# A change to a kernel

A Trainium2 kernel in raw Bass. Each change is traced through the code before it is run; then its result is given, and at the end why.

## The inputs

From the reference program:

~~~python
D_MODEL = 1024
BATCH = 1
SEQ = 128
DEPTH = 2
DEC_BATCH = 1
DEC_SEQ = 256
PAST_LEN = 128
GRID_W = 64
N_MIXERS = 2
N_ATTN_LAYERS = (DEPTH + 1) // 2
N_FOURIER_LAYERS = DEPTH // 2
N_HEADS = 8
HEAD_DIM = 64
V_DIM = 2 * HEAD_DIM
Q_WIDTH = N_HEADS * 2 * HEAD_DIM
K_WIDTH = N_HEADS * 2 * HEAD_DIM
V_WIDTH = N_HEADS * V_DIM
QKV_WIDTH = Q_WIDTH + K_WIDTH + V_WIDTH
ROPE_BASE = 10000.0
Q_BLOCK = 128
N_FOURIER_GROUPS = 8
FOURIER_GROUP_DIM = D_MODEL // N_FOURIER_GROUPS
N_EXPERT_GROUPS = 4
EXPERTS_PER_GROUP = 8
N_EXPERTS = N_EXPERT_GROUPS * EXPERTS_PER_GROUP
D_EXPERT = 256
TOP_K_IN_GROUP = 2
N_MOD = 6
LN_EPS = 1e-5
DEEPNORM_ALPHA = (2.0 * DEPTH) ** 0.25
DEEPNORM_BETA = (8.0 * DEPTH) ** -0.25
kernel_name = "hybrid_diffattn_fnet_hmoe_diffusion_step"
_drawn_inputs = setup_inputs
def setup_inputs(seed: int = 0) -> dict:
    key = jax.random.key(seed)
    ks = jax.random.split(key, 24)
    f32 = jnp.float32
    d = D_MODEL
    def nrm(k, shape, scale):
        return jax.random.normal(k, shape, f32) * scale
    return {
        "x_prompt": nrm(ks[0], (BATCH, SEQ, d), 1.0),
        "x_sample": nrm(ks[1], (DEC_BATCH, DEC_SEQ, d), 1.0),
        "cache_k": nrm(ks[2], (DEC_BATCH, N_ATTN_LAYERS, PAST_LEN, N_HEADS, 2 * HEAD_DIM), 1.0),
        "cache_v": nrm(ks[3], (DEC_BATCH, N_ATTN_LAYERS, PAST_LEN, N_HEADS, V_DIM), 1.0),
        "c": nrm(ks[4], (DEC_BATCH, d), 1.0),
        "c_ctx": nrm(ks[5], (d,), 1.0),
        "w_ada": nrm(ks[6], (DEPTH, d, N_MOD * d), d ** -0.5),
        "b_ada": nrm(ks[7], (DEPTH, N_MOD * d), 0.02),
        "ln_gain": 1.0 + nrm(ks[8], (DEPTH, 2, d), 0.02),
        "ln_bias": nrm(ks[9], (DEPTH, 2, d), 0.02),
        "w_qkv": nrm(ks[10], (N_ATTN_LAYERS, d, QKV_WIDTH), d ** -0.5),
        "w_attn_out": nrm(ks[11], (N_ATTN_LAYERS, V_WIDTH, d), V_WIDTH ** -0.5 * DEEPNORM_BETA),
        "lambda_q1": nrm(ks[12], (N_ATTN_LAYERS, HEAD_DIM), 0.1),
        "lambda_k1": nrm(ks[13], (N_ATTN_LAYERS, HEAD_DIM), 0.1),
        "lambda_q2": nrm(ks[14], (N_ATTN_LAYERS, HEAD_DIM), 0.1),
        "lambda_k2": nrm(ks[15], (N_ATTN_LAYERS, HEAD_DIM), 0.1),
        "subln_gain": 1.0 + nrm(ks[16], (N_ATTN_LAYERS, V_DIM), 0.02),
        "w_fourier_out": nrm(ks[17], (N_FOURIER_LAYERS, d, d), d ** -0.5 * DEEPNORM_BETA),
        "w_router_group": nrm(ks[18], (DEPTH, d, N_EXPERT_GROUPS), d ** -0.5),
        "w_router_expert": nrm(ks[19], (DEPTH, d, N_EXPERTS), d ** -0.5),
        "w_expert_gate": nrm(ks[20], (DEPTH, N_EXPERTS, d, D_EXPERT), d ** -0.5),
        "w_expert_up": nrm(ks[21], (DEPTH, N_EXPERTS, d, D_EXPERT), d ** -0.5),
        "w_expert_down": nrm(ks[22], (DEPTH, N_EXPERTS, D_EXPERT, d), D_EXPERT ** -0.5 * DEEPNORM_BETA),
    }
def setup_inputs(seed=0):
    import zlib
    import numpy as np
    out = dict(_drawn_inputs(seed))
    spreads = {}
    factors = {'lambda_q1': 3.578, 'lambda_q2': 8.0, 'lambda_k2': 3.019, 'subln_gain': 5.857}
    for name, (base, spread) in spreads.items():
        noise = np.random.default_rng([zlib.crc32(name.encode()), seed]).standard_normal(out[name].shape)
        drawn = base * np.exp(spread * noise) if base else spread * noise
        out[name] = __import__('jax').numpy.asarray(drawn.astype(out[name].dtype))
    for name, factor in factors.items():
        out[name] = (out[name] * factor).astype(out[name].dtype)
    return out
~~~

## The kernel

This version passes the check below. Parts that the changes do not touch are left out, as marked.

~~~python
import math
from contextlib import ExitStack
import numpy as np
import concourse.bass as bass
from concourse import mybir
F32 = mybir.dt.float32
I32 = mybir.dt.int32
U32 = mybir.dt.uint32
ALU = mybir.AluOpType
ACT = mybir.ActivationFunctionType
AX = mybir.AxisListType.X
P = 128
D = 1024
KC = D // P
TILES = 3
TOK = TILES * P
HEADS = 8
HD = 64
NMOD = 6
GROUPS, PER_GROUP = 4, 8
EXPERTS = GROUPS * PER_GROUP
# ... lines 22 to 25 left out
NLOG = GROUPS + EXPERTS
SLOTS = 4
# ... lines 28 to 31 left out
SCALE = HD ** -0.5
INVALID = 4096
ADA_UNITS = NMOD * D // 512
QK_W = 768
STEPS = 3 * HEADS
UNITS = [("ada", 0, u) for u in range(4)]
# ... lines 38 to 47 left out
AT = {unit: n for n, unit in enumerate(UNITS)}
# ... lines 49 to 62 left out
def constants():
# ... lines 64 to 90 left out
    def dft(n, scale):
# ... lines 92 to 109 left out
        self.hT = sb("hT", [P, KC, TOK])
# ... lines 111 to 116 left out
        self.col = sb("col", [P, 2, 2, 4, 2])
# ... lines 118 to 120 left out
        self.mv = sb("mv", [P, TILES, 2])
# ... lines 122 to 163 left out
        self.L = small(TILES, NLOG)
# ... lines 165 to 176 left out
        self.tmp = view(0, TILES * D).rearrange("p (t n) -> p t n", t=TILES)
        self.U = view(0, TILES * KC * 2 * P).rearrange("p (t g n) -> p t g n", t=TILES, g=KC)
        self.dft = view(24, NDFT)
        self.gates = view(30, 2 * D).rearrange("p (i n) -> p i n", i=2)
        self.gb = view(38, 2 * D).rearrange("p (i n) -> p i n", i=2)
# ... lines 182 to 188 left out
        self.psum = ctx.enter_context(nc.psum_tensor("psum", [P, 8 * 512], F32))
        self.bank = [self.psum[:, 512 * b:512 * b + 512] for b in range(8)]
# ... lines 191 to 196 left out
def build(nc, A):
    ctx = ExitStack()
    with ctx:
        mem = Memory(nc, ctx)
        bank = mem.bank
        ident = mem.const("ident")
        sems = {}
        def sem(name):
            if name not in sems:
                sems[name] = ctx.enter_context(nc.semaphore(name))
            return sems[name]
        y_dram = [nc.dram_tensor(f"y_scratch{l}", (2 * TOK, D), F32).ap() for l in range(2)]
        t_dram = [nc.dram_tensor(f"table_scratch{l}", (PASSES * PAIRS * P, 1), I32).ap() for l in range(2)]
        cond_in, rows_in, router_in, x_in, lam_in, ctx_in, ints_in = (
            sem(n) for n in ("cond_in", "rows_in", "router_in", "x_in", "lam_in", "ctx_in", "ints_in"))
        bias_in, zeroed, table_clear = sem("bias_in"), sem("zeroed"), sem("table_clear")
        landed = [sem(f"slot_landed{i}") for i in range(SLOTS)]
        down_landed = [sem(f"down_landed{i}") for i in range(SLOTS)]
        cond_ps, silu_done = sem("cond_ps"), sem("silu_done")
        ada_ps, ada_done = sem("ada_ps"), sem("ada_done")
        col_ps, col_done = sem("col_ps"), sem("col_done")
        norm_ready = sem("norm_ready")
        t8_ps, t8_act, t8_dve = sem("t8_ps"), sem("t8_act"), sem("t8_dve")
        qkv_ps, qkv_sb, rope_done = sem("qkv_ps"), sem("qkv_sb"), sem("rope_done")
        kv_stored = [sem(f"kv_stored{b}") for b in range(2)]
        qkT_ps, qT_sb, kT_sb = sem("qkT_ps"), sem("qT_sb"), sem("kT_sb")
        score_ps, nb_done, exp_done = sem("score_ps"), sem("nb_done"), sem("exp_done")
        pd_done, pdT_ps, pdT_sb, pv_ps, o_done = (sem(n) for n in ("pd_done", "pdT_ps", "pdT_sb", "pv_ps", "o_done"))
        lam_done, o_raw = sem("lam_done"), sem("o_raw")
        gate_ps, gate_sb = sem("gate_ps"), sem("gate_sb")
        proj_ps, proj_used = sem("proj_ps"), sem("proj_used")
        gb_in, gb_used = sem("gb_in"), sem("gb_used")
        rows_ps = sem("rows_ps")
        turn_ps, turn_lo, turn_hi = sem("turn_ps"), sem("turn_lo"), sem("turn_hi")
        y_scaled = sem("y_scaled")
        logits_ps, route_in, route_out, pos_ps, msum_done = (
            sem(n) for n in ("logits_ps", "route_in", "route_out", "pos_ps", "msum_done"))
# ... lines 234 to 240 stand in the diff
        gate_up_through, down_through = sem("gate_up_through"), sem("down_through")
        dve_chain, act_chain, pool_chain = sem("dve_chain"), sem("act_chain"), sem("pool_chain")
        def moe_sems(tag):
            names = ("place", "sel_first", "sel", "sidx", "gt_ps", "gt_act", "gt_dve", "u_ps", "sil", "act", "at_ps", "at_sb", "d_ps",
                     "o_act", "o_dve", "scattered", "o_free")
            return {n: sem(f"{n}_{tag}") for n in names}
        main = [moe_sems(f"main{l}") for l in range(2)]
        extra = moe_sems("extra")
        def passes(eng, l, S, first, body, start=None):
            eng.wait_ge(words_done, l + 1)
            with eng.Fori(0, 2) as half:
                word = eng.value_load(mem.words[0:1, bass.ds(half, 1)], min_val=0, max_val=(1 << 24) - 1)
                with eng.Fori(0, PAIRS // 4) as it:
                    for b in range(2):
                        n = half * (PAIRS // 2) + it * 2 + b
                        first(n, b, half * (PAIRS // 4) + it)
# ... lines 257 to 262 left out
                            start(n, b)
        further = {}
        block = ctx.enter_context(nc.Block())
# ... lines 266 to 272 stand in the diff
        def wait_used(eng, n):
            kind, l, u = UNITS[n]
            if kind == "ada":
# ... lines 276 to 284 left out
        def wait_turn(eng, use, t):
            eng.wait_ge(turn_lo, TILES * use + t + 1)
            eng.wait_ge(turn_hi, TILES * use + t + 1)
# ... lines 288 to 291 left out
        def _(sp):
            sp.dma_start(mem.rows[:, :], A["k_rows"]).then_inc(rows_in, 16)
            def load_gate_up(slot, l, e):
                for part, name in enumerate(("w_expert_gate", "w_expert_up")):
# ... lines 296 to 301 left out
            def load(n):
# ... lines 303 to 305 left out
                dst, done = mem.unit(n), landed[n % SLOTS]
                if kind == "ada":
                    sp.dma_start(dst[:, 0:KC * 512].rearrange("p (k n) -> p k n", k=KC),
                                 A["w_ada"][l].rearrange("(k p) n -> p k n", p=P)[:, :, 512 * u:512 * u + 512]
                                 ).then_inc(done, 16)
                elif kind == "qkv":
                    w = A["w_qkv"][0].rearrange("(k p) n -> p k n", p=P)
                    for part in range(3):
                        sp.dma_start(dst.rearrange("p (k n) -> p k n", k=KC)[:, :, 256 * part:256 * part + 256],
                                     w[:, :, D * part + 256 * u:D * part + 256 * u + 256]).then_inc(done, 16)
                elif kind == "out":
                    w = A["w_attn_out"][0] if l == 0 else A["w_fourier_out"][0]
                    sp.dma_start(dst[:, 0:KC * 512].rearrange("p (k n) -> p k n", k=KC),
                                 w.rearrange("(k p) n -> p k n", p=P)[:, :, 512 * u:512 * u + 512]
                                 ).then_inc(done, 16)
# ... lines 321 to 326 left out
            for t in range(TILES):
                src = A["x_prompt"][0] if t == 0 else A["x_sample"][0][(t - 1) * P:t * P, :]
                sp.dma_start(mem.x[:, t, :], src).then_inc(x_in, 16)
# ... lines 330 to 359 left out
        def _(pool):
            chain = [0]
            def link(ins):
                chain[0] += 1
                ins.then_inc(pool_chain, 1)
                pool.wait_ge(pool_chain, chain[0])
# ... lines 366 to 402 left out
            def scatter(S, l, col, n, b):
                pool.tensor_copy(mem.sidx[:, b:b + 1], mem.table[:, bass.ds(col, 1)]).then_inc(S["sidx"], 1)
# ... lines 405 to 414 left out
            for l in range(2):
# ... lines 416 to 426 left out
                def first(n, b, it):
# ... lines 428 to 437 left out
        def _(pe):
            count = {"ada": 0}
            def ada(n, to):
                wait_unit(pe, n)
                if count["ada"] >= 2:
                    pe.wait_ge(ada_done, count["ada"] - (1 if to != 3 else 0))
                w = mem.unit(n)[:, 0:KC * 512].rearrange("p (k n) -> p k n", k=KC)
                out = bank[to]
                for k in range(KC):
                    for j in range(4):
                        last = pe.matmul(out[32 * j:32 * j + 32, 0:P], mem.silu[:, k, :],
                                         w[:, k, P * j:P * j + P], start=(k == 0), stop=(k == KC - 1))
                last.then_inc(ada_ps, 1)
                count["ada"] += 1
# ... lines 452 to 455 left out
            def t8(src):
                for k in range(KC):
                    for t in range(TILES):
                        last = pe.transpose(bank[k][:, P * t:P * t + P], src[:, t, P * k:P * k + P], ident)
                    last.then_inc(t8_ps, 1)
            def turn(t, banks):
                for c in range(KC):
                    last = pe.transpose(bank[banks[c // 4]][:, P * (c % 4):P * (c % 4) + P],
                                        mem.h[:, t, P * c:P * c + P], ident)
                    if c % 4 == 3:
                        last.then_inc(turn_ps, 1)
            def spread(l, vec, i, banks):
                for half in range(2):
                    for j in range(4):
                        last = pe.matmul(banks[half][:, P * j:P * j + P],
# ... lines 471 to 478 stand in the diff
                    for k in range(KC):
                        last = pe.matmul(bank[banks[half]], mem.hT[:, k, P * t:P * t + P], w[:, k, :],
                                         start=(k == 0), stop=(k == KC - 1))
                    last.then_inc(proj_ps, 1)
            pe.wait_ge(cond_in, 32)
            pe.wait_ge(rows_in, 16)
            pe.transpose(bank[0][:, 0:2 * KC], mem.cond[:, :], mem.const("ident")[0:2 * KC, 0:2 * KC]).then_inc(cond_ps, 1)
            pe.wait_ge(silu_done, 2)
            for u in range(2):
# ... lines 488 to 494 stand in the diff
            columns(0)
            def qkv_group(u, g):
                n = AT["qkv", 0, u]
                i = 6 * u + g
                t, half = FIRST_TILES[g // 2], g % 2
                if g == 0:
                    wait_unit(pe, n)
                if u == 0:
                    wait_turn(pe, TURN_LN[0], g // 2)
# ... lines 504 to 506 left out
                for k in range(KC):
                    last = pe.matmul(bank[i % 2][:, 0:384], mem.hT[:, k, P * t:P * t + P],
                                     w[:, k, 384 * half:384 * half + 384], start=(k == 0), stop=(k == KC - 1))
                last.then_inc(qkv_ps, 1)
            def head_transposes(head):
# ... lines 512 to 515 left out
                pe.wait_ge(ada_done, count["ada"])
# ... lines 517 to 523 left out
                pe.transpose(bank[4][:, TOK:TOK + P], mem.ctxk[:, P * head:P * head + P], ident).then_inc(qkT_ps, 1)
# ... lines 525 to 578 left out
            pe.wait_ge(ada_done, 22)
# ... lines 580 to 590 left out
            def gate_up(S, n, b, slots, landings):
                pe.wait_ge(S["gt_act"], n + 1)
                pe.wait_ge(S["gt_dve"], n + 1)
                for done, value in landings:
                    pe.wait_ge(done, value)
# ... lines 596 to 608 left out
            def down(S, n, b, slots, landings):
                pe.wait_ge(S["at_sb"], n + 1)
                for done, value in landings:
                    pe.wait_ge(done, value)
# ... lines 613 to 622 left out
            def mlp(l):
                S, base = main[l], MOE_BASE[l]
                def first(n, b, it):
# ... lines 626 to 640 left out
                    down(extra, k, b, slots, [])
                gt(S, 0)
                passes(pe, l, S, first, body)
# ... lines 644 to 676 stand in the diff
                spread(l, 5, 1, (bank[4], bank[5])).then_inc(gate_ps, 1)
                pe.wait_ge(msum_done, l + 1)
                for t in range(TILES):
# ... lines 680 to 687 left out
                pe.wait_ge(gate_sb, 4 * l + 4)
            wait_t8(pe, T8_O)
            mixer_to_experts(0)
            mlp(0)
            columns(1)
# ... lines 693 to 739 stand in the diff
        def _(act):
            def t8_evict(use):
# ... lines 742 to 756 stand in the diff
            def load_norm(idx):
                if idx >= 1:
                    act.wait_ge(gb_used, idx)
                for i, name in enumerate(("ln_gain", "ln_bias")):
                    act.dma_start(mem.gb[:, i, :], A[name][idx // 2, idx % 2].partition_broadcast(P)).then_inc(gb_in, 16)
            for i, src in enumerate((A["c_ctx"].rearrange("(k p) -> k p", p=P),
                                     A["c"].rearrange("b (k p) -> (b k) p", p=P))):
                act.dma_start(mem.cond[KC * i:KC * i + KC, :], src).then_inc(cond_in, 16)
            act.wait_ge(zeroed, 2)
            for i in range(2):
                act.dma_start(mem.m[i:i + 97:32, :, :, :].rearrange("j l u n -> j (l u) n"),
                              A["b_ada"].rearrange("l (u j n) -> j (l u) n", u=ADA_UNITS, j=4)
                              ).then_inc(bias_in, 16)
            for n, name in enumerate(("lambda_q1", "lambda_k1", "lambda_q2", "lambda_k2")):
# ... lines 771 to 783 left out
            act.wait_ge(col_done, 1)
# ... lines 785 to 788 left out
            for u in range(5):
                for s in range(6):
                    g = 6 * (u - 1) + s
                    if u >= 1 and s % 3 == 0:
                        act.wait_ge(qkT_ps, g // 3 + 1)
                        nc.scalar.copy(mem.qT, bank[3][:, 0:TOK]).then_inc(qT_sb, 1)
                    if u >= 1:
                        w = P if g % 3 == 0 else TOK
                        act.wait_ge(nb_done, g + 1)
                        for j in range(2):
                            nc.scalar.activation(mem.p[g % 2][j][:, 0:w], bank[5 + j][:, 0:w], ACT.Exp,
                                                 bias=mem.nb[:, g % 2, j:j + 1], scale=SCALE,
                                                 accum_out=mem.ssum[:, g % 2, j:j + 1]).then_inc(exp_done, 1)
                    if u < 4:
                        i = 6 * u + s
                        t, half = FIRST_TILES[s // 2], s % 2
# ... lines 805 to 808 left out
                        nc.scalar.copy(mem.qkv[u % 2][:, t, 384 * half:384 * half + 384],
                                       bank[i % 2][:, 0:384]).then_inc(qkv_sb, 1)
            t8_evict(T8_O)
            def gt_evict(S, n, b):
                act.wait_ge(S["gt_ps"], n + 1)
                nc.scalar.copy(mem.GT[b][:, 0:4, :], bank[2].rearrange("p (c s) -> p c s", c=4)
# ... lines 815 to 818 left out
            def o_evict(S, n, b):
                act.wait_ge(S["d_ps"], n + 1)
                act.wait_ge(S["o_free"], n + 1)
                nc.scalar.copy(mem.O[b][:, 0:512], bank[5]).then_inc(S["o_act"], 1)
            further[act] = act.alloc_register("further")
            act.reg_mov(further[act], 0)
            act.sem_inc(extra["o_act"], 1)
            def expert_input(l):
                for t in range(TILES):
# ... lines 828 to 834 stand in the diff
                nc.scalar.activation(mem.r3[:, 6], mem.r3[:, 5], ACT.Exp).then_inc(route_out, 1)
                for i in range(2):
                    gate_evict(4 * l + 3 + i, i, (6, 4)[i])
# ... lines 838 to 841 left out
            def mlp(l):
                S = main[l]
                act.sem_inc(S["o_act"], 1)
                def first(n, b, it):
# ... lines 846 to 853 left out
                passes(act, l, S, first, body)
# ... lines 855 to 859 left out
                if l == 0:
                    act.dma_start(mem.dft, A["k_dft"]).then_inc(dft_in, 16)
                for t in range(TILES):
                    act.wait_ge(y_in[t], 16 * (l + 1))
                    nc.scalar.activation(mem.Y[:, t, 0, :], mem.Y[:, t, 0, :], ACT.Copy,
                                         scale=mem.w[:, 0, t:t + 1]).then_inc(y_scaled, 1)
            load_norm(0)
            gate_evict(1, 0, 6)
            gate_evict(2, 1, 4)
# ... lines 869 to 888 stand in the diff
            for t in range(TILES):
                act.wait_ge(x_done, t + 1)
                dst = A["y_prompt"][0] if t == 0 else A["y_sample"][0][(t - 1) * P:t * P, :]
# ... lines 892 to 894 left out
        def _(dve):
# ... lines 896 to 898 left out
            def mark(ins):
                chain[0] += 1
                ins.then_inc(dve_chain, 1)
                return chain[0]
            def link(ins):
                dve.wait_ge(dve_chain, mark(ins))
            def inverse_sqrt(y, tiles=slice(0, TILES)):
                v, t = mem.rs_v[:, tiles], mem.rs_t[:, tiles]
                link(V.tensor_scalar(t.bitcast(I32), v.bitcast(I32), 1, None, ALU.logical_shift_right))
                link(V.tensor_scalar(y.bitcast(I32), t.bitcast(I32), -1.0, float(0x5F3759DF), ALU.mult, ALU.add))
                for _ in range(3):
                    link(V.tensor_tensor(t, y, y, ALU.mult))
                    link(V.scalar_tensor_tensor(out=t, in0=t, scalar=-0.5, in1=v, op0=ALU.mult, op1=ALU.mult))
                    link(V.scalar_tensor_tensor(out=y, in0=t, scalar=1.5, in1=y, op0=ALU.add, op1=ALU.mult))
            def tile_stats(t):
                for i in range(2):
                    last = V.bn_stats(mem.stats[:, t, i, :], mem.x[:, t, 512 * i:512 * i + 512])
                return last
            def finish_stats(last, tiles=range(TILES)):
                part = slice(tiles[0], tiles[-1] + 1)
                link(last)
                for t in tiles:
                    last = V.bn_aggr(mem.mv[:, t, :], mem.stats[:, t, :, :].rearrange("p i n -> p (i n)"))
# ... lines 922 to 935 stand in the diff
                                       scalar=1.0 if u // 2 in (1, 4) else 0.0, in1=src,
                                       op0=ALU.add, op1=ALU.add).then_inc(ada_done, 1)
            def columns(l):
                dve.wait_ge(col_ps, l + 1)
                V.tensor_copy(mem.col[:, :, :, :, :].rearrange("p s u j i -> p (s u j) i"),
                              bank[3].rearrange("p (c r) -> p c r", r=32)[:, :, 0:2]).then_inc(col_done, 1)
            def t8_evict(use):
                for k in range(1, KC, 2):
                    dve.wait_ge(t8_ps, KC * use + k + 1)
                    V.tensor_copy(mem.hT[:, k, :], bank[k][:, 0:TOK]).then_inc(t8_dve, 1)
# ... lines 946 to 952 stand in the diff
                                           mem.col[:, 1, 1, c, i:i + 1], mem.col[:, 0, 1, c, i:i + 1],
                                           ALU.mult, ALU.add)
                last.then_inc(turn_hi, 1)
            dve.wait_ge(x_in, 48)
            for t in range(TILES):
                last = tile_stats(t)
            finish_stats(last)
            normalised()
            dve.wait_ge(bias_in, 16 * 2)
            for u in range(4):
                ada_add(AT["ada", 0, u])
            columns(0)
            dve.wait_ge(col_done, 1)
            for j in range(TILES):
                turn_evict(0, j)
            dve.wait_ge(lam_in, 16 * 5)
            for i in range(2):
                V.tensor_tensor_reduce(out=mem.lamtmp, in0=mem.lam[:, 2 * i, :], in1=mem.lam[:, 2 * i + 1, :],
                                       scale=1.0, scalar=0.0, op0=ALU.mult, op1=ALU.add,
                                       accum_out=mem.lams[:, i:i + 1]).then_inc(lam_prod, 1)
                dve.wait_ge(lam_prod, i + 1)
            link(V.tensor_scalar(mem.gain8[:, :], mem.gain8[:, :], 1.0 - LAM_INIT, None, ALU.mult))
# ... lines 975 to 978 left out
            def maximum(g):
# ... lines 980 to 984 left out
                V.tensor_scalar(mem.nb[:, g % 2, :], mem.mx[:, g % 2, :], -SCALE, None, ALU.mult).then_inc(nb_done, 1)
            def difference(g):
# ... lines 987 to 992 left out
                V.scalar_tensor_tensor(out=p0[:, 0:w], in0=p1[:, 0:w], scalar=mem.ratio[:, g % 2:g % 2 + 1],
                                       in1=p0[:, 0:w], op0=ALU.mult, op1=ALU.add).then_inc(pd_done, 1)
# ... lines 995 to 998 left out
            def head_norm(g):
# ... lines 1000 to 1007 left out
                if t == TILES - 1:
                    link(V.tensor_scalar(mem.rs_v[:, :], mem.ss[:, :], EPS, None, ALU.add))
                    inverse_sqrt(mem.rs_y[:, :])
                    for i in range(TILES):
                        oi = mem.h[:, i, P * head:P * head + P]
                        V.scalar_tensor_tensor(out=oi, in0=oi, scalar=mem.rs_y[:, i:i + 1], in1=mem.gain8[:, :],
                                               op0=ALU.mult, op1=ALU.mult).then_inc(o_done, 1)
            for u in range(5):
                between = [AT[unit] for unit in BETWEEN[u]]
# ... lines 1017 to 1029 left out
                    if u == 4:
                        ada_add(between[s])
                    if g >= 1:
                        head_norm(g - 1)
# ... lines 1034 to 1049 stand in the diff
                    if idx == 3:
                        ins.then_inc(x_done, 1)
# ... lines 1052 to 1073 stand in the diff
                    x, tmp = mem.x[:, t, :], mem.tmp[:, t, :]
                    mean, rstd = mem.mv[:, t, 0:1], mem.rstd[:, t:t + 1]
                    dve.wait_ge(gate_sb, 4 * l + 1 + i)
# ... lines 1077 to 1083 stand in the diff
                                                    in1=tmp[:, part], op0=ALU.mult, op1=ALU.add))
                        last = V.bn_stats(mem.stats[:, t, half, :], x[:, part])
                    finish_stats(last, [t])
                    if t == 0:
                        dve.wait_ge(gb_in, 32 * (2 * l + 1))
                    link(V.scalar_tensor_tensor(out=x, in0=x, scalar=mean, in1=mem.gb[:, 0, :],
                                                op0=ALU.subtract, op1=ALU.mult))
                    shifted = V.scalar_tensor_tensor(out=x, in0=x, scalar=rstd, in1=mem.gb[:, 1, :],
                                                     op0=ALU.mult, op1=ALU.add)
                    if t < TILES - 1:
                        link(shifted)
                    else:
                        shifted.then_inc(gb_used, 1)
                        dve.wait_ge(gb_used, 2 * l + 1)
                    finish_stats(tile_stats(t), [t])
                    dve.wait_ge(rows_ps, 2 * l + 1 + i)
                    link(V.scalar_tensor_tensor(out=tmp, in0=x, scalar=mean, in1=mem.psum[:, 2048:2048 + D],
                                                op0=ALU.subtract, op1=ALU.mult))
                    V.scalar_tensor_tensor(
                        out=mem.h[:, t, :].rearrange("p (c k) -> p k c", c=KC),
                        in0=tmp.rearrange("p (k c) -> p k c", c=KC), scalar=rstd,
                        in1=mem.psum[:, 2048 + D:2048 + 2 * D].rearrange("p (k c) -> p k c", c=KC),
                        op0=ALU.mult, op1=ALU.add).then_inc(norm_ready, 1)
                route(l)
            def first_true(dst, tmp, eq, n, top):
                shape = [P, TILES, n]
                w = mem.const("descend")[:, 8 - n:8].unsqueeze(1)
                link(V.tensor_tensor(tmp, eq, bc(w, shape), ALU.mult))
                link(V.tensor_reduce(top, tmp, AX, ALU.max))
                link(V.tensor_tensor(dst, tmp, bc(top.unsqueeze(2), shape), ALU.is_equal))
# ... lines 1114 to 1120 left out
                                                  scalar=place[:, TILES + t:TILES + t + 1], in1=mem.sel[:, t, :],
                                                  op0=ALU.is_equal, op1=ALU.add)
                last.then_inc(S["sel"], 1)
            def route(l):
# ... lines 1125 to 1131 stand in the diff
                V.tensor_tensor(r12[0], lg, bc(r3[:, 0].unsqueeze(2), s4), ALU.subtract).then_inc(route_in, 1)
                link(V.tensor_tensor(r12[2], lg, bc(r3[:, 0].unsqueeze(2), s4), ALU.is_equal))
                first_true(r12[2], r12[3], r12[2], GROUPS, r3[:, 1])
                group = r12[2]
                link(V.tensor_tensor(mem.r96, le, bc(group.unsqueeze(3), s32), ALU.mult))
# ... lines 1137 to 1140 left out
                link(V.scalar_tensor_tensor(out=r24[4], in0=r24[2], scalar=-3.0e38, in1=r24[0],
                                            op0=ALU.mult, op1=ALU.add))
                link(V.tensor_reduce(r3[:, 4], r24[4], AX, ALU.max))
                V.tensor_tensor(r3[:, 5], r3[:, 4], r3[:, 2], ALU.subtract).then_inc(route_in, 1)
                link(V.tensor_tensor(r24[5], r24[4], bc(r3[:, 4].unsqueeze(2), s8), ALU.is_equal))
                first_true(r24[6], r24[7], r24[5], PER_GROUP, r3[:, 7])
                for k, one in enumerate((r24[2], r24[6])):
                    for g in range(GROUPS):
                        last = V.tensor_tensor(mem.M[k][:, :, PER_GROUP * g:PER_GROUP * g + PER_GROUP], one,
                                               bc(group[:, :, g:g + 1], s8), ALU.mult)
# ... lines 1151 to 1189 left out
            def up_times(S, n, b):
                dve.wait_ge(S["sil"], n + 1)
                V.tensor_tensor(mem.act[b], mem.sil[b], bank[b][:, FE:2 * FE], ALU.mult).then_inc(S["act"], 1)
# ... lines 1193 to 1205 left out
            def mlp(l):
                S = main[l]
                dve.sem_inc(S["o_dve"], 1)
                def first(n, b, it):
# ... lines 1210 to 1217 left out
                def body(n, b, r, k):
# ... lines 1219 to 1224 left out
                    dve.sem_inc(gate_up_through, 1)
                    at_evict(extra, k, b)
                    o_evict(extra, k, b)
# ... lines 1228 to 1234 stand in the diff
                    dve.wait_ge(y_scaled, TILES * l + t + 1)
                    summed[t] = mark(V.scalar_tensor_tensor(out=y[:, t, 0, :], in0=y[:, t, 1, :],
                                                            scalar=mem.w[:, 1, t:t + 1], in1=y[:, t, 0, :],
                                                            op0=ALU.mult, op1=ALU.add))
                def gate(t):
                    dve.wait_ge(dve_chain, summed[t])
                    gated[t] = mark(V.tensor_tensor(y[:, t, 0, :], y[:, t, 0, :],
                                                    mem.gates[:, 0 if t == 0 else 1, :], ALU.mult))
                def onto(t):
                    dve.wait_ge(dve_chain, gated[t])
                    out[t] = mark(V.scalar_tensor_tensor(out=mem.x[:, t, :], in0=mem.x[:, t, :], scalar=ALPHA,
                                                         in1=y[:, t, 0, :], op0=ALU.mult, op1=ALU.add))
# ... lines 1247 to 1289 stand in the diff
_OUTS = [("y_prompt", (1, P, D)), ("y_sample", (1, 2 * P, D)), ("new_cache_k", (1, 1, P, HEADS, 2 * HD)),
         ("new_cache_v", (1, 1, P, HEADS, 2 * HD))]
def kernel(**inputs):
# ... lines 1293 to 1304 left out
~~~

## The check

Each version is built for the chip and then run in the instruction-level simulator with its race detector on. The run must end, and the outputs must be finite and agree with the reference within bounds. A version can fail by a data race, a semaphore race, a deadlock, NaN or inf, wrong values, a read of memory that it has not written, or a refusal by the build. The simulator fills memory that was never written with NaN and refuses most reads of bytes that still belong to an earlier tile.

## Change 1, to the kernel above

~~~diff
--- before.py
+++ after.py
@@ -234,7 +234,7 @@
         slot_done, ids_out, table_in, words_done, mlp_end = (
             sem(n) for n in ("slot_done", "ids_out", "table_in", "words_done", "mlp_end"))
         dft_in, chan_ps, chan_act, chan_dve = sem("dft_in"), sem("chan_ps"), sem("chan_act"), sem("chan_dve")
-        four_ps, four_act, four_dve = sem("four_ps"), sem("four_act"), sem("four_dve")
+        four_ps, four_sb = sem("four_ps"), sem("four_sb")
         y_in = [sem(f"y_in{t}") for t in range(TILES)]
         x_done, out_done, lam_prod = sem("x_done"), sem("out_done"), sem("lam_prod")
         turns = sem("turns")
@@ -266,7 +266,8 @@
         T8_O = 0
         TURN_ROUTE, TURN_LN = [1, 3], [0, 2]
         FIRST_TILES = (1, 2, 0)
-        FIRST_BANKS = ((0, 1), (2, 5), (6, 7))
+        TURN_BANKS = [((0, 1), (2, 5), (6, 7)), ((5, 6), (6, 7), (3, 4))]
+        CHAN_BANKS = (0, 1, 3, 4) + (6, 7, 3, 4) * 2
         def wait_unit(eng, n):
             eng.wait_ge(landed[n % SLOTS], LANDED[n])
         ADA_ORDER = [n for n, unit in enumerate(UNITS) if unit[0] == "ada"]
@@ -471,8 +472,8 @@
                                          mem.const("sel")[:, P * (2 * j + i):P * (2 * j + i) + P],
                                          mem.m[:, l, 2 * vec + half, :], start=True, stop=True)
                 return last
-            def project(l, t, banks):
-                for half in range(2):
+            def project(l, t, banks, halves=(0, 1)):
+                for half in halves:
                     n = AT["out", l, half]
                     wait_unit(pe, n)
                     w = mem.unit(n)[:, 0:KC * 512].rearrange("p (k n) -> p k n", k=KC)
@@ -488,7 +489,7 @@
                 ada(AT["ada", 0, u], 3 + u)
             for j, t in enumerate(FIRST_TILES):
                 pe.wait_ge(norm_ready, t + 1)
-                turn(t, FIRST_BANKS[j])
+                turn(t, TURN_BANKS[0][j])
             for u in range(2, 4):
                 ada(AT["ada", 0, u], 3 + u % 2)
             pe.wait_ge(ada_done, 4)
@@ -644,33 +645,36 @@
                 pe.drain().then_inc(mlp_end, 1)
             def router(l, t):
                 for k in range(KC):
-                    last = pe.matmul(bank[2][:, NLOG * t:NLOG * t + NLOG], mem.hT[:, k, P * t:P * t + P],
+                    last = pe.matmul(bank[0][:, NLOG * t:NLOG * t + NLOG], mem.hT[:, k, P * t:P * t + P],
                                      mem.wr[:, l, k, :], start=(k == 0), stop=(k == KC - 1))
                 return last
             def mixer_to_experts(l):
-                spread(l, 2, 0, (bank[6], bank[7])).then_inc(gate_ps, 1)
+                if l == 0:
+                    spread(l, 2, 0, (bank[6], bank[7])).then_inc(gate_ps, 1)
+                    project(l, 0, (0, 1))
                 spread(l, 2, 1, (bank[4], bank[5])).then_inc(gate_ps, 1)
-                project(l, 0, (0, 1))
                 pe.wait_ge(gate_sb, 4 * l + 2)
                 spread(l, 4, 0, (bank[4], bank[5]))
                 spread(l, 3, 0, (bank[6], bank[7])).then_inc(rows_ps, 1)
                 project(l, 1, (2, 3))
+                pe.wait_ge(proj_used, 6 * l + 2)
+                project(l, 2, (0, 1), (0,))
                 pe.wait_ge(norm_ready, 6 * l + 4)
                 spread(l, 4, 1, (bank[4], bank[5]))
                 spread(l, 3, 1, (bank[6], bank[7])).then_inc(rows_ps, 1)
-                turn(0, (0, 1))
                 pe.wait_ge(proj_used, 6 * l + 4)
-                project(l, 2, (2, 3))
+                turn(0, (2, 3))
+                project(l, 2, (0, 1), (1,))
                 pe.wait_ge(norm_ready, 6 * l + 5)
                 wait_turn(pe, TURN_ROUTE[l], 0)
-                turn(1, (0, 1))
+                turn(1, (2, 3))
                 pe.wait_ge(router_in, 64)
                 pe.wait_ge(proj_used, 6 * (l + 1))
                 router(l, 0)
                 wait_turn(pe, TURN_ROUTE[l], 1)
                 router(l, 1)
                 pe.wait_ge(norm_ready, 6 * l + 6)
-                turn(2, (0, 1))
+                turn(2, (2, 3))
                 spread(l, 5, 0, (bank[6], bank[7])).then_inc(gate_ps, 1)
                 wait_turn(pe, TURN_ROUTE[l], 2)
                 router(l, 2).then_inc(logits_ps, 1)
@@ -693,47 +697,50 @@
             pe.wait_ge(col_done, 2)
             def turn_tile(t):
                 pe.wait_ge(norm_ready, 7 + t)
-                if t >= 1:
-                    wait_turn(pe, TURN_LN[1], t - 1)
-                turn(t, (5, 6))
+                turn(t, TURN_BANKS[1][t])
             def over_channels(t):
                 wait_turn(pe, TURN_LN[1], t)
-                for gp in range(4):
-                    n = 4 * t + gp
-                    if n >= 4:
-                        pe.wait_ge(chan_act if n % 2 == 0 else chan_dve, (n - 4) // 2 + 1)
+                for n in range(4 * t, 4 * t + 4):
+                    if n >= 8:
+                        pe.wait_ge(chan_act if n % 2 == 0 else chan_dve, (n - 8) // 2 + (5 if n % 2 == 0 else 1))
                     for i in range(2):
-                        last = pe.matmul(bank[(0, 1, 3, 4)[n % 4]][:, 256 * i:256 * i + 256],
-                                         mem.hT[:, 2 * gp + i, P * t:P * t + P], mem.dft[:, 0:256],
+                        last = pe.matmul(bank[CHAN_BANKS[n]][:, 256 * i:256 * i + 256],
+                                         mem.hT[:, 2 * (n % 4) + i, P * t:P * t + P], mem.dft[:, 0:256],
                                          start=True, stop=True)
                     last.then_inc(chan_ps, 1)
-            for i in range(2):
-                ada(AT["ada", 1, ADA_UNITS - 2 + i], (2, 7)[i])
+            pos_p = mem.dft[:, 256:512].rearrange("p (s n) -> p s n", s=2)
+            pos_l = mem.dft[:, 512:].rearrange("p (t s n) -> p t s n", t=2, s=2)
             turn_tile(0)
-            turn_tile(1)
             pe.wait_ge(dft_in, 16)
             over_channels(0)
+            pe.wait_ge(chan_act, 4)
+            for g in range(KC):
+                for s in range(2):
+                    last = pe.matmul(bank[(2, 5)[g // 4]][:, P * (g % 4):P * (g % 4) + P],
+                                     mem.U[:, 0, g, P * s:P * s + P], pos_p[:, s, :], start=(s == 0), stop=(s == 1))
+                if g % 4 == 3:
+                    last.then_inc(four_ps, 1)
+            spread(1, 2, 0, (bank[6], bank[7])).then_inc(gate_ps, 1)
+            pe.wait_ge(four_sb, 2)
+            project(1, 0, (0, 1))
+            for i in range(2):
+                ada(AT["ada", 1, ADA_UNITS - 2 + i], (2, 5)[i])
+            pe.wait_ge(gate_sb, 5)
+            turn_tile(1)
             turn_tile(2)
             over_channels(1)
             over_channels(2)
-            pe.wait_ge(chan_act, 2 * TILES)
-            pe.wait_ge(chan_dve, 2 * TILES)
-            pos_p = mem.dft[:, 256:512].rearrange("p (s n) -> p s n", s=2)
-            pos_l = mem.dft[:, 512:].rearrange("p (t s n) -> p t s n", t=2, s=2)
+            pe.wait_ge(chan_act, 8)
+            pe.wait_ge(chan_dve, 4)
+            pe.wait_ge(ada_done, 2 * ADA_UNITS)
             for g in range(KC):
-                out = bank[5 + g % 2]
                 if g >= 2:
-                    pe.wait_ge(four_act if g % 2 == 0 else four_dve, (g - 2) // 2 + 1)
-                for s in range(2):
-                    pe.matmul(out[:, 0:P], mem.U[:, 0, g, P * s:P * s + P], pos_p[:, s, :],
-                              start=(s == 0), stop=(s == 1))
+                    pe.wait_ge(four_sb, g + 1)
                 for i, (t, s) in enumerate(((0, 0), (0, 1), (1, 0), (1, 1))):
-                    last = pe.matmul(out[:, P:TOK], mem.U[:, 1 + t, g, P * s:P * s + P], pos_l[:, t, s, :],
-                                     start=(i == 0), stop=(i == 3))
+                    last = pe.matmul(bank[(2, 5)[g % 2]][:, 0:2 * P], mem.U[:, 1 + t, g, P * s:P * s + P],
+                                     pos_l[:, t, s, :], start=(i == 0), stop=(i == 3))
                 last.then_inc(four_ps, 1)
-            pe.wait_ge(four_act, KC // 2)
-            pe.wait_ge(four_dve, KC // 2)
-            pe.wait_ge(ada_done, 2 * ADA_UNITS)
+            pe.wait_ge(four_sb, KC + 2)
             mixer_to_experts(1)
             mlp(1)
         @block.scalar
@@ -742,15 +749,16 @@
                 for k in range(0, KC, 2):
                     act.wait_ge(t8_ps, KC * use + k + 1)
                     nc.scalar.copy(mem.hT[:, k, :], bank[k][:, 0:TOK]).then_inc(t8_act, 1)
-            def turn_evict(l, j):
+            def turn_evict(l, j, part=0):
                 t = FIRST_TILES[j] if l == 0 else j
                 i = 0 if t == 0 else 1
-                src = bank[FIRST_BANKS[j][0] if l == 0 else 5]
-                act.wait_ge(turn_ps, 2 * (TILES * TURN_LN[l] + j) + 1)
+                src = bank[TURN_BANKS[l][j][part]]
+                act.wait_ge(turn_ps, 2 * (TILES * TURN_LN[l] + j) + part + 1)
                 for c in range(4):
-                    last = nc.scalar.activation(mem.hT[:, c, P * t:P * t + P], src[:, P * c:P * c + P], ACT.Identity,
-                                                bias=mem.col[:, 0, 0, c, i:i + 1], scale=mem.col[:, 1, 0, c, i:i + 1])
-                last.then_inc(turn_lo, 1)
+                    last = nc.scalar.activation(mem.hT[:, 4 * part + c, P * t:P * t + P], src[:, P * c:P * c + P],
+                                                ACT.Identity, bias=mem.col[:, 0, part, c, i:i + 1],
+                                                scale=mem.col[:, 1, part, c, i:i + 1])
+                last.then_inc((turn_lo, turn_hi)[part], 1)
             def gate_evict(n, i, banks):
                 act.wait_ge(gate_ps, n)
                 nc.scalar.copy(mem.gates[:, i, :], mem.psum[:, 512 * banks:512 * banks + D]).then_inc(gate_sb, 1)
@@ -828,7 +836,7 @@
                     for part, done in enumerate((turn_lo, turn_hi)):
                         act.wait_ge(turn_ps, 2 * (TILES * TURN_ROUTE[l] + t) + part + 1)
                         nc.scalar.copy(mem.hT[:, 4 * part:4 * part + 4, P * t:P * t + P],
-                                       bank[part].rearrange("p (c s) -> p c s", c=4)).then_inc(done, 1)
+                                       bank[2 + part].rearrange("p (c s) -> p c s", c=4)).then_inc(done, 1)
                 act.wait_ge(route_in, 2 * l + 1)
                 nc.scalar.activation(mem.r12[1], mem.r12[0], ACT.Exp).then_inc(route_out, 1)
                 act.wait_ge(route_in, 2 * l + 2)
@@ -869,20 +877,27 @@
             expert_input(0)
             mlp(0)
             act.wait_ge(col_done, 2)
-            turn_evict(1, 0)
+            def chan_evict(n):
+                act.wait_ge(chan_ps, n + 1)
+                nc.scalar.copy(mem.U[:, n // 4, 2 * (n % 4):2 * (n % 4) + 2, :],
+                               bank[CHAN_BANKS[n]].rearrange("p (g n) -> p g n", g=2)).then_inc(chan_act, 1)
+            for part in range(2):
+                turn_evict(1, 0, part)
+            for n in range(4):
+                chan_evict(n)
+            for part in range(2):
+                act.wait_ge(four_ps, part + 1)
+                nc.scalar.copy(mem.hT[:, 4 * part:4 * part + 4, 0:P],
+                               bank[(2, 5)[part]].rearrange("p (g n) -> p g n", g=4)).then_inc(four_sb, 1)
+            gate_evict(5, 0, 6)
             turn_evict(1, 1)
-            for n in range(0, 4 * TILES, 2):
-                t, gp = n // 4, n % 4
-                if n == 4:
-                    turn_evict(1, 2)
-                act.wait_ge(chan_ps, n + 1)
-                nc.scalar.copy(mem.U[:, t, 2 * gp:2 * gp + 2, :],
-                               bank[(0, 1, 3, 4)[n % 4]].rearrange("p (g n) -> p g n", g=2)).then_inc(chan_act, 1)
-            for g in range(0, KC, 2):
-                act.wait_ge(four_ps, g + 1)
-                nc.scalar.copy(mem.hT[:, g, :], bank[5 + g % 2][:, 0:TOK]).then_inc(four_act, 1)
+            turn_evict(1, 2)
+            for n in range(4, 4 * TILES, 2):
+                chan_evict(n)
             load_norm(2)
-            gate_evict(5, 0, 6)
+            for g in range(KC):
+                act.wait_ge(four_ps, g + 3)
+                nc.scalar.copy(mem.hT[:, g, P:TOK], bank[(2, 5)[g % 2]][:, 0:2 * P]).then_inc(four_sb, 1)
             gate_evict(6, 1, 4)
             expert_input(1)
             mlp(1)
@@ -922,14 +937,14 @@
                 link(last)
                 link(V.tensor_scalar(mem.rs_v[:, part], mem.mv[:, part, 1], EPS, None, ALU.add))
                 inverse_sqrt(mem.rstd[:, part], part)
-            def normalised():
-                for t in range(TILES):
+            def normalised(tiles=range(TILES)):
+                for t in tiles:
                     V.tensor_scalar(mem.h[:, t, :], mem.x[:, t, :], mem.mv[:, t, 0:1], mem.rstd[:, t:t + 1],
                                     ALU.subtract, ALU.mult).then_inc(norm_ready, 1)
             def ada_add(n):
                 l, u = UNITS[n][1:]
                 first, last = l == 0 and u < 4, l == 1 and u >= ADA_UNITS - 2
-                src = bank[3 + u % 2 if first else (2, 7)[u % 2] if last else 3][:, 0:P]
+                src = bank[3 + u % 2 if first else (2, 5)[u % 2] if last else 3][:, 0:P]
                 ada_count[0] += 1
                 dve.wait_ge(ada_ps, ada_count[0])
                 V.scalar_tensor_tensor(out=mem.m[:, l, u, :], in0=mem.m[:, l, u, :],
@@ -946,7 +961,7 @@
             def turn_evict(l, j):
                 t = FIRST_TILES[j] if l == 0 else j
                 i = 0 if t == 0 else 1
-                src = bank[FIRST_BANKS[j][1] if l == 0 else 6]
+                src = bank[TURN_BANKS[l][j][1]]
                 dve.wait_ge(turn_ps, 2 * (TILES * TURN_LN[l] + j) + 2)
                 for c in range(4):
                     last = V.tensor_scalar(mem.hT[:, 4 + c, P * t:P * t + P], src[:, P * c:P * c + P],
@@ -1034,16 +1049,16 @@
             pdT_evict(STEPS - 1)
             head_norm(STEPS - 1)
             t8_evict(T8_O)
-            def post_norm(idx, last):
-                finish_stats(last)
+            def post_norm(idx, last, tiles):
+                finish_stats(last, tiles)
                 dve.wait_ge(gb_in, 32 * (idx + 1))
-                scaled, out = [None] * TILES, [None] * TILES
-                def scale(t):
-                    scaled[t] = mark(V.scalar_tensor_tensor(out=mem.x[:, t, :], in0=mem.x[:, t, :],
-                                                            scalar=mem.mv[:, t, 0:1], in1=mem.gb[:, 0, :],
-                                                            op0=ALU.subtract, op1=ALU.mult))
-                def shift(t):
-                    dve.wait_ge(dve_chain, scaled[t])
+                for t in tiles:
+                    last = mark(V.scalar_tensor_tensor(out=mem.x[:, t, :], in0=mem.x[:, t, :],
+                                                       scalar=mem.mv[:, t, 0:1], in1=mem.gb[:, 0, :],
+                                                       op0=ALU.subtract, op1=ALU.mult))
+                shifted = {}
+                for j, t in enumerate(tiles):
+                    dve.wait_ge(dve_chain, last - len(tiles) + 1 + j)
                     ins = V.scalar_tensor_tensor(out=mem.x[:, t, :], in0=mem.x[:, t, :],
                                                  scalar=mem.rstd[:, t:t + 1], in1=mem.gb[:, 1, :],
                                                  op0=ALU.mult, op1=ALU.add)
@@ -1052,22 +1067,16 @@
                     elif t == TILES - 1:
                         ins.then_inc(gb_used, 1)
                     else:
-                        out[t] = mark(ins)
-                scale(0)
-                scale(1)
-                shift(0)
-                scale(2)
-                shift(1)
+                        shifted[t] = mark(ins)
                 if idx == 3:
-                    shift(2)
                     return None
-                dve.wait_ge(dve_chain, out[0])
-                tile_stats(0)
-                shift(2)
-                dve.wait_ge(dve_chain, out[1])
-                tile_stats(1)
-                dve.wait_ge(gb_used, idx + 1)
-                return tile_stats(2)
+                for t in tiles:
+                    if t in shifted:
+                        dve.wait_ge(dve_chain, shifted[t])
+                    else:
+                        dve.wait_ge(gb_used, idx + 1)
+                    last = tile_stats(t)
+                return last
             def mixer_to_experts(l):
                 for t in range(TILES):
                     i = 0 if t == 0 else 1
@@ -1077,7 +1086,7 @@
                     for half in range(2):
                         n, part = 6 * l + 2 * t + half + 1, slice(512 * half, 512 * half + 512)
                         dve.wait_ge(proj_ps, n)
-                        V.tensor_tensor(tmp[:, part], bank[(2 if t == 1 or t == 2 else 0) + half],
+                        V.tensor_tensor(tmp[:, part], bank[(2 if t == 1 else 0) + half],
                                         mem.gates[:, i, part], ALU.mult).then_inc(proj_used, 1)
                         dve.wait_ge(proj_used, n)
                         link(V.scalar_tensor_tensor(out=x[:, part], in0=x[:, part], scalar=ALPHA,
@@ -1125,7 +1134,7 @@
                 r3, r12, r24 = mem.r3, mem.r12, mem.r24
                 s4, s8, s32 = [P, TILES, GROUPS], [P, TILES, PER_GROUP], [P, TILES, GROUPS, PER_GROUP]
                 dve.wait_ge(logits_ps, l + 1)
-                link(V.tensor_copy(mem.L.rearrange("p t n -> p (t n)"), bank[2][:, 0:TILES * NLOG]))
+                link(V.tensor_copy(mem.L.rearrange("p t n -> p (t n)"), bank[0][:, 0:TILES * NLOG]))
                 lg = mem.L[:, :, 0:GROUPS]
                 le = mem.L[:, :, GROUPS:].rearrange("p t (g e) -> p t g e", g=GROUPS)
                 link(V.tensor_reduce(r3[:, 0], lg, AX, ALU.max))
@@ -1228,7 +1237,7 @@
                     dve.sem_inc(down_through, 1)
                 gt_evict(S, 0, 0)
                 passes(dve, l, S, first, body)
-            def combine(l):
+            def combine(l, tiles):
                 y = mem.Y
                 summed, gated, out = ([None] * TILES for _ in range(3))
                 def add_second(t):
@@ -1247,43 +1256,33 @@
                 def sums(t):
                     dve.wait_ge(dve_chain, out[t])
                     return tile_stats(t)
-                add_second(0)
-                gate(0)
-                add_second(1)
-                onto(0)
-                gate(1)
-                sums(0)
-                add_second(2)
-                onto(1)
-                gate(2)
-                sums(1)
-                onto(2)
-                return post_norm(2 * l + 1, sums(2))
+                for step in (add_second, gate, onto):
+                    for t in tiles:
+                        step(t)
+                for t in tiles:
+                    last = sums(t)
+                return post_norm(2 * l + 1, last, tiles)
             for b in range(2):
                 dve.wait_ge(kv_stored[b], 64)
             mixer_to_experts(0)
             mlp(0)
             columns(1)
-            finish_stats(combine(0))
-            normalised()
-            dve.wait_ge(col_done, 2)
+            for tiles in ([0], [1, 2]):
+                finish_stats(combine(0, tiles), tiles)
+                normalised(tiles)
             for i in range(2):
                 ada_add(AT["ada", 1, ADA_UNITS - 2 + i])
-            turn_evict(1, 0)
+            dve.wait_ge(col_done, 2)
             turn_evict(1, 1)
-            for n in range(1, 4 * TILES, 2):
-                t, gp = n // 4, n % 4
-                if n == 5:
-                    turn_evict(1, 2)
+            turn_evict(1, 2)
+            for n in range(5, 4 * TILES, 2):
                 dve.wait_ge(chan_ps, n + 1)
-                V.tensor_copy(mem.U[:, t, 2 * gp:2 * gp + 2, :],
-                              bank[(0, 1, 3, 4)[n % 4]].rearrange("p (g n) -> p g n", g=2)).then_inc(chan_dve, 1)
-            for g in range(1, KC, 2):
-                dve.wait_ge(four_ps, g + 1)
-                V.tensor_copy(mem.hT[:, g, :], bank[5 + g % 2][:, 0:TOK]).then_inc(four_dve, 1)
+                V.tensor_copy(mem.U[:, n // 4, 2 * (n % 4):2 * (n % 4) + 2, :],
+                              bank[CHAN_BANKS[n]].rearrange("p (g n) -> p g n", g=2)).then_inc(chan_dve, 1)
             mixer_to_experts(1)
             mlp(1)
-            combine(1)
+            for tiles in ([0], [1, 2]):
+                combine(1, tiles)
 _INS = ["x_prompt", "x_sample", "cache_k", "cache_v", "c", "c_ctx", "w_ada", "b_ada", "ln_gain", "ln_bias", "w_qkv",
         "w_attn_out", "lambda_q1", "lambda_k1", "lambda_q2", "lambda_k2", "subln_gain", "w_fourier_out",
         "w_router_group", "w_router_expert", "w_expert_gate", "w_expert_up", "w_expert_down"]
~~~

### Trace

1. Hunks, in order.
 - Semaphores: `four_act`/`four_dve` become `four_sb`.
 - Tables: `TURN_BANKS` for both layers; `CHAN_BANKS` = (0,1,3,4,6,7,3,4,6,7,3,4).
 - `project` gains `halves`; the first turns take `TURN_BANKS[0]`.
 - PE `router` goes to bank 0. `mixer_to_experts` has new placement, and layer 1's first spread and projection leave it.
 - PE Fourier: tile 0 goes through channels, positions and projection first; then the two ada units (banks 2, 5), tiles 1 and 2, and positions in banks 2/5.
 - ACT: `turn_evict` gains `part`; `expert_input` reads banks 2/3; `chan_evict`, `four_sb` copies, `gate_evict(5,0,6)` earlier.
 - DVE: `normalised(tiles)`, `ada_add` source (2,5), turn banks, `post_norm`/`combine` by tile list, `tmp` source banks, route from bank 0, odd channel evictions from n=5.

2. Layer 0's mixer, banks 0 to 3. `project(l, 0, (0, 1))` gives `proj_ps` 1 and 2, and tile 1 takes banks 2 and 3 for 3 and 4. PE then waits `proj_used, 6 * l + 2`, so bank 0 has been read before half 0 of tile 2 enters it as `proj_ps` 5. `turn(0, (2, 3))` follows `proj_used` 4. Half 1 enters bank 1 as `proj_ps` 6, and its earlier content was consumed at 2. DVE's `(2 if t == 1 else 0) + half` reads the same banks.

3. Does the router overwrite a projection in bank 0? `pe.wait_ge(proj_used, 6 * (l + 1))` stands before `router(l, 0)`, so all six halves have been read. Each of the three 36-column groups closes before the next starts. `route` copies bank 0 after `logits_ps`, from `router(l, 2)`. Turns 1 and 2 reuse banks 2/3 after `wait_turn` for tiles 0 and 1, and `expert_input` reads `bank[2 + part]`. These agree.

4. `post_norm` chain numbers. For tiles [1, 2] two marks are made, say 10 and 11. The waits are 11-2+1+0=10 and 11. For [0] the wait is the single mark. Only t=2 increments `gb_used`, once per call of the old meaning. In layer 0, tile 0's `norm_ready` becomes 7, then 8 and 9, which matches `7 + t`.

5. Tile 0 of layer 1. `turn_tile(0)` writes banks 5 and 6. ACT evicts both parts, raising `turn_lo` and `turn_hi` to 7; `wait_turn(pe, 2, 0)` asks 3·2+0+1=7. Channels n=0..3 go to banks 0,1,3,4, and ACT evicts all four, so `chan_act` is 4. PE waits for 4, then fills banks 2 and 5, with `four_ps` 1 and 2. Bank 5 was freed by turn 0's eviction. The copies write `hT[:, :, 0:P]` after over_channels(0) has read it, since `four_ps` follows in PE order. `four_sb` 2 is waited on before `project(1, 0, (0, 1))`, whose banks 0/1 were emptied by `chan_act` 4.

6. Does `spread(1, 2, 0)` into banks 6/7 meet a reader? Bank 6's turn was evicted (wait at 7). ACT's `gate_evict(5, 0, 6)` raises `gate_sb` to 5, which PE awaits before `turn_tile(1)` into banks 6/7. The ada units use banks 2 and 5 after `four_sb` 2, and DVE reads `(2, 5)[u % 2]`. Those close. Whether the ada and out units sit in slots without a cycle, and where `mem.Y` lies relative to `mem.U`, depends on lines left out.

7. Semaphore writers. `turn_hi` gets its seventh increment from ACT and its eighth and ninth from DVE. DVE's eighth needs `turn_ps` from `turn_tile(1)`, which PE issues after awaiting `gate_sb` 5, later on ACT than that seventh increment. So the two increments are ordered.

8. `turn_tile(2)`: `turn(t, TURN_BANKS[1][t])` gives banks (3, 4). Their last content, channels 2 and 3, is gone by `chan_act` 4. The old wait `if t >= 1: wait_turn(pe, TURN_LN[1], t - 1)` is removed; tiles 1 and 2 occupy different banks, so these two writes do not need it between themselves.

9. `over_channels(1)` follows directly. It waits `wait_turn(pe, TURN_LN[1], 1)`, so `turn_lo` and `turn_hi` >= 3·2+1+1=8. The loop is n=4..7:
 - n=4: bank 6; n=5: bank 7. Turn 1 lived there and has been evicted at 8.
 - n=6: `CHAN_BANKS[6]` = 3. `if n >= 8` is false, so no wait.
 - n=7: `CHAN_BANKS[7]` = 4. No wait either.
 Banks 3 and 4 now hold the transposes of tile 2. Who has read them by then?

10. Readers of those banks: ACT's `turn_evict(1, 2)` takes `bank[TURN_BANKS[1][2][0]]` = bank 3 in four activations, and DVE's takes bank 4 in four `tensor_scalar`s. They raise `turn_lo` and `turn_hi` to 9. Value 8 is signalled by the end of `turn_evict(1, 1)`, which precedes `turn_evict(1, 2)` on each engine, so 8 says nothing about the reads of tile 2. The wait for 9 stands at the head of `over_channels(2)`, after n=6 and n=7 were issued.

11. Could another wait order it? Between `turn_tile(2)` and n=6, PE executes only that wait for 8 and the matmuls of n=4 and 5. ACT's evictions of n=4 onward come after `turn_evict(1, 2)` in its queue, but PE does not wait on them before n=8. Nothing orders the matmul writes into banks 3/4 with the ACT and DVE reads. The Trainium skill's PSUM page says that a TensorE write against an engine's read on the same bank and quadrant raises a collision, with no arbitration; a write landing first would also replace tile 2's transposes by channel products.

12. The remaining counts. n=8: `chan_act` 0+5=5, meaning n=4 evicted. n=9: `chan_dve` 1, n=5. n=10: 6, n=6. n=11: 3//2+1=2, n=7. Final waits 8 and 4 match. Positions: g=2 waits `four_sb` 3, the copy of g=0; the last wait is 10. ACT waits `four_ps` g+3, from 3 to 10. `tmp` shares the start of `U`, but tile 0's write follows `proj_ps` 7, after PE read `U` tile 0; tile 2's follows the position matmuls. Nothing further fails in what is printed.

13. Forecast: the unordered accesses of steps 9 to 11 exist on every schedule, since they come from missing waits, so a race report is expected on PSUM bank 3 or 4 in layer 1, before any comparison of values. A deadlock through the unseen load order is only a possibility and ranks below it.

Verdict before the run: it fails with a data race (chance of passing: 4 in 100).

### Result

The version failed with a data race.

~~~text
PsumBankConflict: PSUM bank conflict (core 0): PE WRITE(psum) and the earlier Activation READ(psum) both use PSUM bank 3, partitions 0-31, and nothing orders them: the earlier instruction is Activation instruction #216 and engine PE is only synchronized with Activation instructions through #212.
Prior Instruction I-4139 : ACT Activation out=[dt.float32@hT_set+1408:[[3072, 128], [1, 128]]] in=[dt.float32@psum_set+1920:[[4096, 128], [1, 128]], dt.float32@col_set+7:[[32, 128], [1, 1]], dt.float32@col_set+23:[[32, 128], [1, 1]], 0] func=ActivationFunctionType.Identity  update:S[turn_lo]++1
Current Instruction I-3166 :  PE Matmult out=[dt.float32@psum_set+1536:[[4096, 128], [1, 256]]] in=[dt.float32@arena_set+6144:[[12800, 128], [1, 256]], dt.float32@hT_set+1664:[[3072, 128], [1, 128]]] start_tensor_calc=True stop_tensor_calc=True tile_size=(128, 128) tile_position=(0, 0) 
~~~

## Trying a fix

Steps 9 to 11 found this. Activation #216 is the fourth read of tile 2's `turn_evict`, raising `turn_lo` to 9; #212 ends tile 1's. The matmul is n=6, bank 3. Both `turn_lo` and `turn_hi` must reach 9 first; bank 4's DVE reader, at n=7, needs it too.

~~~diff
--- before.py
+++ after.py
@@ -702,4 +702,6 @@
                 wait_turn(pe, TURN_LN[1], t)
                 for n in range(4 * t, 4 * t + 4):
+                    if n == 6:
+                        wait_turn(pe, TURN_LN[1], 2)
                     if n >= 8:
                         pe.wait_ge(chan_act if n % 2 == 0 else chan_dve, (n - 8) // 2 + (5 if n % 2 == 0 else 1))
~~~

`wait_turn` for tile 2 puts n=6 and n=7 behind the last ACT and DVE reads of banks 3 and 4. Both engines evict tile 2 before any channel product of tile 1, and `turn_tile(2)` is already issued, so no cycle arises. The run had reached n=6, so earlier loads and projections progressed. Counts stay unchanged. A hidden fault in the later positions, layer 1's mixer or left-out lines remains a small risk. Chance of passing: 90 in 100.

The patched version passed the check.

The run confirms that the added wait clears the reported conflict and that outputs agree; the patched version was not run on a chip. It cures the fault at banks 3 and 4. "Both `turn_lo` and `turn_hi` must reach 9 first" asks more than n=6 needs: bank 3 needs `turn_lo`, bank 4 `turn_hi`. Given up is n=6 running during DVE's reads of bank 4; n=4 and n=5 keep their overlap.

## Why change 1 failed

A write to a PSUM bank must be ordered after the last reads of that bank and quadrant by other engines, for example by a wait for the value that those reads raise or by a chain of waits that implies it. The PSUM page of the Trainium skill decides the chip: engines that touch one bank and quadrant together raise an unarbitrated collision. A chip is exposed too (not run). Before the change the turns of layer 1's `turn_tile` used banks 5 and 6 and the channel products banks 0, 1, 3 and 4, so no channel product entered a bank of these turns.

The trace in hindsight. The forecast was right, by the right cause; steps 9 to 11 decided it. The result names bank 3 and ACT; bank 4 with DVE is the same gap by the code, not named by the message.

Step 6 left slot order and the place of `mem.Y` to lines not printed; the patched version, which differs from the failing one only by the added wait and its condition, settles them for the check. No second fault showed.

To carry over. When a change moves work to other PSUM banks, compare what each bank's next writer waits for with the semaphore value that the bank's last readers raise; a wait for the tile that the writer works on need not cover them.
